# A change to a kernel

A Trainium2 kernel in Tile. Each change is traced through the code before it is run; then its result is given, and at the end why.

## The inputs

From the reference program:

~~~python
D_MODEL = 1024
BATCH = 1
SEQ = 2048
DEPTH = 2
CHUNK = 64
MIX_WIDTH = D_MODEL
ATT_HEADS = 8
ATT_HEAD_DIM = 64
ATT_WIDTH = ATT_HEADS * ATT_HEAD_DIM
LEFT_CHUNKS = 8
BAND = (LEFT_CHUNKS + 1) * CHUNK
REL_CLIP = 256
RET_HEADS = 4
RET_HEAD_DIM = 128
RET_WIDTH = RET_HEADS * RET_HEAD_DIM
SPLIT_WIDTHS = (ATT_WIDTH, ATT_WIDTH, ATT_WIDTH, ATT_WIDTH,
                RET_WIDTH, RET_WIDTH, RET_WIDTH, RET_WIDTH)
IN_WIDTH = sum(SPLIT_WIDTHS)
EPS = 1e-6
ROPE_BASE = 10000.0
NEG_INF = -1e30
kernel_name = "hybrid_chunked_attn_retention"
_drawn_inputs = setup_inputs
def setup_inputs(seed: int = 0) -> dict:
    key = jax.random.key(seed)
    kx, kg, ki, ko, kb, kf = jax.random.split(key, 6)
    x = jax.random.normal(kx, (BATCH, SEQ, D_MODEL), jnp.float32)
    positions = jnp.arange(SEQ, dtype=jnp.int32)
    norm_gain = 1.0 + 0.02 * jax.random.normal(kg, (DEPTH, D_MODEL), jnp.float32)
    w_in = jax.random.normal(ki, (DEPTH, D_MODEL, IN_WIDTH), jnp.float32) * D_MODEL ** -0.5
    w_out = jax.random.normal(ko, (DEPTH, MIX_WIDTH, D_MODEL), jnp.float32) * MIX_WIDTH ** -0.5
    rel_bias = 0.1 * jax.random.normal(kb, (DEPTH, ATT_HEADS, 2 * REL_CLIP + 1), jnp.float32)
    final_gain = 1.0 + 0.02 * jax.random.normal(kf, (D_MODEL,), jnp.float32)
    return {"x": x, "positions": positions, "norm_gain": norm_gain, "w_in": w_in,
            "w_out": w_out, "rel_bias": rel_bias, "final_gain": final_gain}
def setup_inputs(seed=0):
    import zlib
    import numpy as np
    out = dict(_drawn_inputs(seed))
    spreads = {}
    factors = {'rel_bias': 8.0, 'final_gain': 2.703}
    for name, (base, spread) in spreads.items():
        noise = np.random.default_rng([zlib.crc32(name.encode()), seed]).standard_normal(out[name].shape)
        drawn = base * np.exp(spread * noise) if base else spread * noise
        out[name] = __import__('jax').numpy.asarray(drawn.astype(out[name].dtype))
    for name, factor in factors.items():
        out[name] = (out[name] * factor).astype(out[name].dtype)
    return out
~~~

## The kernel

This version passes the check below. Parts that the changes do not touch are left out, as marked.

~~~python
from contextlib import ExitStack
import concourse.bass as bass
import concourse.tile as tile
from concourse import mybir
from concourse.masks import make_identity
from concourse._compat import with_exitstack
F16 = mybir.dt.float16
BF16 = mybir.dt.bfloat16
F32 = mybir.dt.float32
I32 = mybir.dt.int32
AF = mybir.ActivationFunctionType
ALU = mybir.AluOpType
AX = mybir.AxisListType
PSUM = bass.MemoryType.PSUM
DRAM = bass.MemoryType.DRAM
P = 128
EPS = 1e-6
SQRT_HALF_PI = 1.5707963267948966
RELW = 767
NEG = -1e20
@with_exitstack
def hybrid_trunk(ctx: ExitStack, tc: tile.TileContext, x, pos, gain, w_in, w_out, rel, fgain,
                 invf, dmask, dcol, out):
    nc = tc.nc
    SEQ, D = x.shape
    DEPTH = w_in.shape[0]
    KT = D // P
    NT = SEQ // P
    NS = SEQ // 512
    NSW = 4
    act, dve, pool, pe, sp = nc.scalar, nc.vector, nc.gpsimd, nc.tensor, nc.sync
    cp = ctx.enter_context(tc.tile_pool(name="cp", bufs=1))
    b1 = ctx.enter_context(tc.tile_pool(name="b1", bufs=1))
    b2 = ctx.enter_context(tc.tile_pool(name="b2", bufs=2))
    b3 = ctx.enter_context(tc.tile_pool(name="b3", bufs=3))
    hp = ctx.enter_context(tc.tile_pool(name="hp", bufs=NS))
    w4 = ctx.enter_context(tc.tile_pool(name="w4", bufs=5))
    gp = ctx.enter_context(tc.tile_pool(name="gp", bufs=5))
    dp = ctx.enter_context(tc.tile_pool(name="dp", bufs=1, space=DRAM))
    psD = ctx.enter_context(tc.tile_pool(name="psD", bufs=2, space=PSUM))
    psS = ctx.enter_context(tc.tile_pool(name="psS", bufs=1, space=PSUM))
    psR = ctx.enter_context(tc.tile_pool(name="psR", bufs=2, space=PSUM))
    warm = cp.tile([P, 1], F32, tag="warm", name="warm")
    pool.memset(warm, 0.0)
    act.activation(warm, warm, AF.Exp)
    ones = cp.tile([P, P], BF16, tag="ones", name="ones")
    pool.memset(ones, 1.0)
    ident = cp.tile([P, P], F32, tag="ident", name="ident")
    make_identity(nc, ident)
    mhalf = cp.tile([P, 1], F32, tag="mhalf", name="mhalf")
    pool.memset(mhalf, -0.5)
    gsb = cp.tile([P, DEPTH * KT], F32, tag="gsb", name="gsb")
    invf_sb = cp.tile([P, 1], F32, tag="invf", name="invf_sb")
    msk = cp.tile([P, 4, P], F32, tag="msk", name="msk")
    dcs = cp.tile([P, 12], F32, tag="dcs", name="dcs")
    y_d = [dp.tile([P, D], F32, tag=f"y_d{t}", name=f"y_d{t}") for t in range(NT)]
    x_d = [dp.tile([P, D], F32, tag=f"x_d{t}", name=f"x_d{t}") for t in range(NT)]
    tab_d = [dp.tile([2, P, 512], F32, tag=f"tab{n}", name=f"tab{n}") for n in range(NS)]
    TWO_PI = 6.283185307179586
    P1 = TWO_PI * 4096.0
    PA, PB, PC, PD = 25600.0, 134.0, 1.921875, 84.0 / 16384.0
    PE_ = P1 - PA - PB - PC - PD
    QA = 6.28125
    QB = round((TWO_PI - QA) * 2.0 ** 21) / 2.0 ** 21
    QC = TWO_PI - QA - QB
    MAGIC = 12582912.0
    PI_CL = 3.14159250259399414
    def tables(n):
        T = n
        pi = b1.tile([P, 256], I32, tag="raw", name=f"pi{n}")
        for hf in range(2):
            o = n * 512 + hf * 256
            sp.dma_start(pi[hf * 64:(hf + 1) * 64, :], pos[None, o:o + 256].to_broadcast([64, 256]))
        wk = w4.tile([P, 4, 256], F32, tag="w4", name=f"rtw{T}")
        ang, k, r, k2 = (wk[:, i, :] for i in range(4))
        dve.tensor_copy(ang, pi)
        dve.tensor_scalar(ang, ang, invf_sb[:, 0:1], None, op0=ALU.mult)
        def rnd(dst, src, mul):
            dve.tensor_scalar(dst, src, mul, MAGIC, op0=ALU.mult, op1=ALU.add)
            dve.tensor_scalar(dst, dst, -MAGIC, None, op0=ALU.add)
        def sub(dst, kk, c):
            dve.scalar_tensor_tensor(out=dst, in0=kk, scalar=-c, in1=dst, op0=ALU.mult, op1=ALU.add)
        rnd(k, ang, 1.0 / P1)
        for c in (PA, PB, PC):
            sub(ang, k, c)
        yield
        dve.scalar_tensor_tensor(out=r, in0=k, scalar=-(PD + PE_), in1=ang, op0=ALU.mult, op1=ALU.add)
        rnd(k2, r, 1.0 / TWO_PI)
        sub(ang, k2, QA)
        sub(ang, k, PD)
        sub(ang, k2, QB)
        sub(ang, k, PE_)
        sub(ang, k2, QC)
        yield
        dve.tensor_scalar(ang, ang, PI_CL, -PI_CL, op0=ALU.min, op1=ALU.max)
        dve.tensor_scalar(k, ang, SQRT_HALF_PI, -TWO_PI, op0=ALU.is_gt, op1=ALU.mult)
        dve.scalar_tensor_tensor(out=k, in0=ang, scalar=SQRT_HALF_PI, in1=k, op0=ALU.add, op1=ALU.add)
        dve.tensor_scalar(k, k, PI_CL, -PI_CL, op0=ALU.min, op1=ALU.max)
        act.activation(r, ang, AF.Sin)
        act.activation(k2, k, AF.Sin)
        dve.tensor_scalar(ang, r, -1.0, None, op0=ALU.mult)
        yield
        for hf in range(2):
            sl = slice(hf * 64, hf * 64 + 64)
            cs = slice(hf * 256, hf * 256 + 256)
            sp.dma_start(tab_d[n][0, 0:64, cs], k2[sl, :])
            sp.dma_start(tab_d[n][0, 64:128, cs], k2[sl, :])
            sp.dma_start(tab_d[n][1, 0:64, cs], ang[sl, :])
            sp.dma_start(tab_d[n][1, 64:128, cs], r[sl, :])
        tab_done[0] = True
        yield
    def pow2_scale(mx, lo, nm):
        e = b2.tile([P, 1], I32, tag="p2e", name=f"e{nm}")
        s = b2.tile([P, 1], I32, tag="p2s", name=f"s{nm}", bufs=8)
        i = b2.tile([P, 1], I32, tag="p2i", name=f"i{nm}", bufs=24)
# ... lines 116 to 121 left out
    def mul_cols(tag, a, b, c, nm, bufs=4):
        t_ = b2.tile([P, 1], F32, tag=tag, name=f"{tag}{nm}", bufs=bufs)
        if b is None:
            pool.tensor_scalar(t_, a, c, None, op0=ALU.mult)
        else:
            pool.tensor_scalar(t_, a, c, None, op0=ALU.mult)
            pool.tensor_tensor(t_, t_, b, op=ALU.mult)
        return t_
    hT = {}
    def rms(xt, scale, nm, on_dve=False):
        sq = w4.tile([P, D], F32, tag="w4", name=f"sq{nm}")
        ss = b2.tile([P, 1], F32, tag="ss", name=f"ss{nm}")
        if on_dve:
            dve.tensor_tensor_reduce(out=sq, in0=xt, in1=xt, scale=1.0, scalar=0.0, op0=ALU.mult, op1=ALU.add,
                                     accum_out=ss)
        else:
            act.activation(sq, xt, AF.Square, accum_out=ss)
        dve.tensor_scalar(ss, ss, 1.0 / (D * scale * scale), EPS / (scale * scale), op0=ALU.mult, op1=ALU.add)
        rs = b2.tile([P, 1], F32, tag="rs", name=f"rs{nm}")
        pool.tensor_tensor(rs, ss, mhalf, op=ALU.pow)
        return rs, sq
    def norm(l, t, xt, on_dve=False):
        n, a = divmod(t, 4)
        if a == 0:
            hT[l, n] = (hp.tile([P, KT, 512], F16, tag="hTh", name=f"hTh{l}_{n}"),
                        hp.tile([P, KT, 512], F16, tag="hTl", name=f"hTl{l}_{n}"))
        hh, hl = hT[l, n]
        rs, xr = rms(xt, 1024.0, f"n{l}_{t}", on_dve)
        act.activation(xr, xt, AF.Copy, scale=rs[:, 0:1])
        yield
        transpose_split(xr, hh[:, :, a * P:(a + 1) * P], hl[:, :, a * P:(a + 1) * P], f"n{l}_{t}")
        yield
    def transpose_split(src, dh, dl, nm):
        pt = psS.tile([P, KT, P], F32, tag="pt", name=f"pt{nm}")
        for kt in range(KT):
            pe.transpose(pt[:, kt, :], src[:, kt * P:(kt + 1) * P], ident)
        act.activation(dh, pt, AF.Copy)
        dve.tensor_tensor(dl, pt, dh, op=ALU.subtract)
    TSEC = (0, 1, 4, 5)
    VSEC = (2, 6, 3, 7)
    def load_sec(src, nm):
        st = w4.tile([P, KT, P], F32, tag="w4", name=f"st{nm}")
        sp.dma_start(st, src.rearrange("(k p) c -> p k c", p=P))
        return st
    def gained(st, l, on_dve=False):
        eng = dve if on_dve else pool
        eng.tensor_tensor(st, st, gsb[:, l * KT:(l + 1) * KT, None].to_broadcast([P, KT, P]), op=ALU.mult)
    def absmax(st, nm):
        m1 = b2.tile([P, 1], F32, tag="m1", name=f"m1{nm}", bufs=4)
        dve.tensor_reduce(m1, st.rearrange("p k c -> p (k c)"), axis=AX.X, op=ALU.max, apply_absolute_value=True)
        return m1
    def allsum(m1, nm):
        mb = b2.tile([P, 1], BF16, tag="mb", name=f"mb{nm}")
        dve.tensor_copy(mb, m1)
        ps = psR.tile([P, 512], F32, tag="small", name=f"ms{nm}")
        pe.matmul(ps[:, 0:1], ones, mb, start=True, stop=True)
        m2 = b2.tile([P, 1], F32, tag="m2", name=f"m2{nm}")
        dve.tensor_scalar(m2, ps[:, 0:1], 2.0 ** -20, None, op0=ALU.max)
        return m2
    def convert(st, dh, dl, s_):
        act.activation(dh, st, AF.Copy, scale=s_[:, 0:1])
        yield
        dve.scalar_tensor_tensor(out=dl, in0=st, scalar=s_[:, 0:1], in1=dh, op0=ALU.mult, op1=ALU.subtract)
        yield
    class Grp:
        tdone = 0
        vdone = 0
    def prep_T(l, s, g):
        nm = f"T{l}_{s}"
        g.h = b3.tile([P, 4, KT, P], F16, tag="wh", name=f"wh{nm}")
        g.l = b3.tile([P, 4, KT, P], F16, tag="wl", name=f"wl{nm}")
        sv, iv = [None] * 4, [None] * 4
        c0 = s * P
        sts = [load_sec(w_in[l, :, TSEC[0] * 512 + c0:TSEC[0] * 512 + c0 + P], f"{nm}0")]
        yield
        for j in range(4):
            if j < 3:
                o = TSEC[j + 1] * 512 + c0
                sts.append(load_sec(w_in[l, :, o:o + P], f"{nm}{j + 1}"))
            gained(sts[j], l, (l, s, j) == (0, 0, 0))
            yield
            m1 = absmax(sts[j], f"{nm}{j}")
            yield
            yield
            m = allsum(m1, f"{nm}{j}")
            sv[j], iv[j] = pow2_scale(m, None, f"{nm}{j}")
            yield from convert(sts[j], g.h[:, j], g.l[:, j], sv[j])
            g.tdone = j + 1
            if j == 1:
                g.negc = mul_cols("negc", iv[0], iv[1], -(2.0 ** 9), nm)
                g.cinv = mul_cols("cinv", sv[0], sv[1], 2.0 ** -9, nm)
            if j == 2:
                g.urq = mul_cols("urq", iv[2], None, 2.0 ** -10, nm)
            if j == 3:
                g.urk = mul_cols("urk", iv[3], None, 2.0 ** -10, nm)
    def prep_V(l, s, g):
        nm = f"V{l}_{s}"
        g.vh = b3.tile([P, KT, 512], F16, tag="wh", name=f"wh{nm}")
        g.vl = b3.tile([P, KT, 512], F16, tag="wl", name=f"wl{nm}")
        c0 = s * P
        sts = []
        def ld(j):
            o = VSEC[j] * 512 + c0
            sts.append(load_sec(w_in[l, :, o:o + P], f"{nm}{j}"))
        def cv(j, s_):
            return convert(sts[j], g.vh[:, :, j * P:(j + 1) * P], g.vl[:, :, j * P:(j + 1) * P], s_)
        ld(0)
        ld(1)
        yield
        iv = [None] * 3
        for j in range(2):
            gained(sts[j], l)
            yield
            m1 = absmax(sts[j], f"{nm}{j}")
            yield
            yield
            m = allsum(m1, f"{nm}{j}")
            sv, iv[j] = pow2_scale(m, None, f"{nm}{j}")
            yield from cv(j, sv)
            ld(2 + j)
        gained(sts[2], l)
        m2 = absmax(sts[2], f"{nm}2")
        yield
        gained(sts[3], l)
        m3 = absmax(sts[3], f"{nm}3")
        dve.tensor_tensor(m2, m2, m3, op=ALU.max)
        yield
        yield
        m = allsum(m2, f"{nm}2")
        sv, iv[2] = pow2_scale(m, None, f"{nm}2")
        g.urv = mul_cols("urv", iv[1], None, 2.0 ** -10, nm)
        g.ugh = mul_cols("ugh", iv[2], None, 2.0 ** -11, nm)
        g.ka = mul_cols("ka", iv[0], iv[2], 2.0 ** -19, nm)
        gk = mul_cols("gqk", iv[2], dcs[:, 4 + s:5 + s], 2.0 ** -11, nm)
        dve.tensor_tensor(gk, gk, gk, op=ALU.mult)
        dve.reciprocal(gk, gk)
        g.ra = mul_cols("ra", gk, dcs[:, 8 + s:9 + s], 1.0, nm)
        g.re = mul_cols("re", gk, None, EPS, nm)
        yield from cv(2, sv)
        yield from cv(3, sv)
        g.vdone = 4
    def prep_Omax(l, go):
        nm = f"O{l}"
        mm = b2.tile([P, 1], F32, tag="omax", name=f"omax{nm}")
        st = load_sec(w_out[l, :, 0:P], f"{nm}m0")
        for j in range(KT):
            yield
            m1 = absmax(st, f"{nm}m{j}")
            if j + 1 < KT:
                st = load_sec(w_out[l, :, (j + 1) * P:(j + 2) * P], f"{nm}m{j + 1}")
            if j == 0:
                dve.tensor_copy(mm, m1)
            else:
                dve.tensor_tensor(mm, mm, m1, op=ALU.max)
        yield
        yield
        m = allsum(mm, nm)
        sv, iv = pow2_scale(m, None, nm)
        go.os = b2.tile([P, 1], F32, tag="o_s", name=f"o_s{l}")
        go.oi = b2.tile([P, 1], F32, tag="o_i", name=f"o_i{l}")
# ... lines 282 to 284 left out
    def prep_O(l, c, g, go):
        nm = f"O{l}_{c}"
        g.vh = b3.tile([P, KT, 512], F16, tag="wh", name=f"wh{nm}")
        g.vl = b3.tile([P, KT, 512], F16, tag="wl", name=f"wl{nm}")
        sts = [load_sec(w_out[l, :, c * 512:c * 512 + P], f"{nm}0")]
        yield
        for j in range(4):
            if j < 3:
                o = c * 512 + (j + 1) * P
                sts.append(load_sec(w_out[l, :, o:o + P], f"{nm}{j + 1}"))
            yield from convert(sts[j], g.vh[:, :, j * P:(j + 1) * P], g.vl[:, :, j * P:(j + 1) * P], go.os)
    toep = {}
    def bias_scratch(l, s):
        for hh in range(2):
            h = 2 * s + hh
            d = dp.tile([P * RELW], F32, tag=f"toep{l}_{h}", name=f"toep{l}_{h}")
            sp.dma_start(d.rearrange("(p w) -> p w", w=RELW),
                         rel[l * 8 + h:l * 8 + h + 1, :].to_broadcast([P, RELW]))
            toep[l, h] = d
        yield
    def bias_tiles(l, s, g):
        g.bias = []
        for hh in range(2):
            h = 2 * s + hh
            bt = b3.tile([P, 640], F32, tag="bias", name=f"bias{l}_{h}")
            sp.dma_start(bt, toep[l, h][127:127 + P * (RELW - 1)].rearrange("(p w) -> p w", w=RELW - 1)[:, 0:640])
            pool.memset(bt[0:64, 576:640], NEG)
            pool.memset(bt[64:128, 0:64], NEG)
            dve.tensor_scalar(bt, bt, g.cinv[:, 0:1], None, op0=ALU.mult)
            g.bias.append(bt)
            yield
    ring = {}
    class St:
        pass
    def dense_T(l, s, n, g, st):
        hh, hl = hT[l, n]
        nm = f"{l}_{s}_{n}"
        st.tabc = b1.tile([P, 512], F32, tag="tabc", name=f"tabc{nm}")
        st.tabs = b1.tile([P, 512], F32, tag="tabs", name=f"tabs{nm}")
        for j in range(4):
# ... lines 325 to 329 left out
            ps = psD.tile([P, 512], F32, tag="dense", name=f"dT{nm}_{j}")
# ... lines 331 to 348 left out
            if j == 0:
                st.q = b2.tile([P, 2, 512], F16, tag="q", name=f"q{nm}")
                qh = b1.tile([P, 512], F16, tag="qh", name=f"qh{nm}")
                ql = b1.tile([P, 512], F16, tag="ql", name=f"ql{nm}")
# ... lines 353 to 358 left out
            elif j == 1:
                st.k = b3.tile([P, 2, 512], F16, tag="k", name=f"k{nm}")
                st.kl = b3.tile([P, 512], F16, tag="kl", name=f"kl{nm}")
                kh = b1.tile([P, 512], F16, tag="qh", name=f"kh{nm}")
# ... lines 363 to 367 left out
            else:
                u = g.urq if j == 2 else g.urk
                raw = b1.tile([P, 512], F32, tag="raw", name=f"raw{nm}_{j}")
                swp = b1.tile([P, 512], F32, tag="swp", name=f"swp{nm}_{j}")
                rot = b2.tile([P, 512], F32, tag=f"rot{j}", name=f"rot{nm}_{j}")
                act.activation(raw, ps, AF.Copy, scale=u[:, 0:1])
                sp.dma_start(swp[0:64, :], raw[64:128, :])
                sp.dma_start(swp[64:128, :], raw[0:64, :])
                pool.tensor_tensor(rot, raw, st.tabc, op=ALU.mult)
                pool.tensor_tensor(swp, swp, st.tabs, op=ALU.mult)
                dve.tensor_tensor(rot, rot, swp, op=ALU.add)
                if j == 2:
                    st.rq = rot
                else:
                    st.rk = rot
            yield
    def dense_V(l, s, n, g, st):
        hh, hl = hT[l, n]
        nm = f"{l}_{s}_{n}"
        st.vh = b3.tile([P, 4, P], F16, tag="vh", name=f"vh{nm}")
        st.vl = b3.tile([P, 4, P], F16, tag="vl", name=f"vl{nm}")
        st.rv, st.g = [], []
        while g.vdone < 4:
            pull(1)
        for a in range(4):
            ps = psD.tile([P, 512], F32, tag="dense", name=f"dV{nm}_{a}")
# ... lines 394 to 400 left out
            rv = gp.tile([P, P], F32, tag="rv", name=f"rv{nm}_{a}")
            gt = gp.tile([P, 256], F32, tag="gt", name=f"gt{nm}_{a}")
# ... lines 403 to 411 left out
    def attention(l, s, n, g, st, prev):
        units = []
        for a in range(4):
            for hx in range(2):
                units.append((a, hx))
        ya = {}
        pend = None
        def qk(a, hx):
            u = St()
            u.a, u.hx = a, hx
            nm = f"{l}_{s}_{n}_{a}_{hx}"
            u.nm = nm
            w1 = (4 - a) * P if n > 0 else 0
            w2 = (a + 1) * P
            u.W = w1 + w2
            base = 512 - w1
            S = psS.tile([P, 1024], F32, tag="S", name=f"S{nm}")
            cs = slice(a * P, (a + 1) * P)
            pieces = []
            if w1:
                pieces.append((prev, a * P, 512, base))
            pieces.append((st, 0, w2, 512))
            r = slice(hx * 64, hx * 64 + 64)
            for (q_, c0, c1, o) in pieces:
                pe.matmul(S[:, o:o + c1 - c0], st.q[:, hx, cs], q_.k[:, hx, c0:c1], start=True, stop=False)
            for (q_, c0, c1, o) in pieces:
                pe.matmul(S[:, o:o + c1 - c0], st.q[r, hx, cs], q_.kl[r, c0:c1], start=False, stop=True)
            sb = b1.tile([P, 640], F32, tag="sb", name=f"sb{nm}")
            nm_ = b2.tile([P, 1], F32, tag="nmx", name=f"nmx{nm}")
            dve.tensor_tensor_reduce(out=sb[:, 0:u.W], in0=S[:, base:512 + w2], in1=g.bias[hx][:, 640 - u.W:640],
                                     scale=g.negc[:, 0:1], scalar=3.0e38, op0=ALU.add, op1=ALU.min, accum_out=nm_)
            u.p = b2.tile([P, 640], F32, tag="p", name=f"p{nm}")
            u.l = b2.tile([P, 1], F32, tag="l", name=f"l{nm}")
            act.activation(u.p[:, 0:u.W], sb[:, 0:u.W], AF.Exp, bias=nm_[:, 0:1], scale=-1.0, accum_out=u.l)
            return u
        def tp(u):
            nb = u.W // P
            pt = psS.tile([P, KT, P], F32, tag="pt", name=f"pt{u.nm}")
            for b in range(nb):
                pe.transpose(pt[:, b, :], u.p[:, b * P:(b + 1) * P], ident)
            u.ph = b2.tile([P, 5, P], F16, tag="ph", name=f"ph{u.nm}")
            u.pl = b2.tile([P, 5, P], F16, tag="pl", name=f"pl{u.nm}")
            act.activation(u.ph[:, 0:nb, :], pt[:, 0:nb, :], AF.Copy, scale=2.0 ** 14)
            dve.scalar_tensor_tensor(out=u.pl[:, 0:nb, :], in0=pt[:, 0:nb, :], scalar=2.0 ** 14, in1=u.ph[:, 0:nb, :],
                                     op0=ALU.mult, op1=ALU.subtract)
            u.r = b2.tile([P, 1], F32, tag="rl", name=f"rl{u.nm}")
            dve.reciprocal(u.r, u.l)
            dve.tensor_tensor(u.r, u.r, g.ka, op=ALU.mult)
        def pv(u):
            nb = u.W // P
            t = 4 * n + u.a
            o = psR.tile([P, 512], F32, tag="small", name=f"o{u.nm}")
            vs = slice(u.hx * 64, u.hx * 64 + 64)
            for b in range(nb):
                tk = t - nb + 1 + b
                q_ = st if tk // 4 == n else prev
                a_ = tk % 4
                pe.matmul(o[:, 0:64], u.ph[:, b, :], q_.vh[:, a_, vs], start=(b == 0), stop=False)
                pe.matmul(o[:, 0:64], u.ph[:, b, :], q_.vl[:, a_, vs], start=False, stop=False)
                pe.matmul(o[:, 0:64], u.pl[:, b, :], q_.vh[:, a_, vs], start=False, stop=(b == nb - 1))
            if u.hx == 0:
                ya[u.a] = b2.tile([P, P], F32, tag="ya", name=f"ya{u.nm}")
            y = ya[u.a]
            dve.scalar_tensor_tensor(out=y[:, vs], in0=o[:, 0:64], scalar=u.r[:, 0:1], in1=st.g[u.a][:, vs],
                                     op0=ALU.mult, op1=ALU.mult)
            if u.hx == 1:
                sp.dma_start(y_d[t][:, s * P:(s + 1) * P], y)
        ret = retention(l, s, n, g, st)
        for i, (a, hx) in enumerate(units):
            u = qk(a, hx)
            yield
            if pend is not None:
                pv(pend)
            if i % 2 == 1:
                next(ret, None)
            yield
            tp(u)
            if i % 2 == 0:
                next(ret, None)
            pend = u
            yield
        pv(pend)
        yield
    def retention(l, s, n, g, st):
        for a in range(4):
# ... lines 497 to 500 left out
            r1 = psR.tile([P, 512], F32, tag="small", name=f"r1{nm}")
            pe.matmul(r1[:, 0:P], st.rk[:, cs], st.rq[:, cs], start=True, stop=True)
            dT = b1.tile([P, P], F32, tag="dT", name=f"dT{nm}")
            if not last:
                pe.transpose(r1[:, P:2 * P], st.rk[:, cs], ident)
                kt_ = b1.tile([P, P], F32, tag="ktok", name=f"ktok{nm}")
# ... lines 507 to 509 left out
            r2 = psR.tile([P, 512], F32, tag="small", name=f"r2{nm}")
# ... lines 511 to 513 left out
            if not last:
                pe.matmul(r2[:, P:2 * P], kt_, st.rv[a], start=True, stop=True)
                ns = b2.tile([P, P], F32, tag="state", name=f"state{nm}")
# ... lines 517 to 522 left out
            ss = b2.tile([P, 1], F32, tag="rss", name=f"rss{nm}")
            sq = b1.tile([P, P], F32, tag="rsq", name=f"rsq{nm}")
            act.activation(sq, r2[:, 0:P], AF.Square, accum_out=ss)
            dve.tensor_scalar(ss, ss, g.ra[:, 0:1], g.re[:, 0:1], op0=ALU.mult, op1=ALU.add)
            pool.tensor_tensor(ss, ss, mhalf, op=ALU.pow)
            y = b2.tile([P, P], F32, tag="yr", name=f"yr{nm}")
            dve.scalar_tensor_tensor(out=y, in0=r2[:, 0:P], scalar=ss[:, 0:1], in1=st.g[a][:, P:256],
                                     op0=ALU.mult, op1=ALU.mult)
            sp.dma_start(y_d[t][:, 512 + s * P:512 + (s + 1) * P], y)
            yield
    def y_load(l, t):
        u = St()
        u.nm = f"y{l}_{t}"
        u.t = t
        u.y = w4.tile([P, D], F32, tag="w4", name=f"yy{u.nm}")
        sp.dma_start(u.y, y_d[t])
        return u
    def x_load(l, u):
        u.x = w4.tile([P, D], F32, tag="w4", name=f"xx{u.nm}")
        sp.dma_start(u.x, x[u.t * P:(u.t + 1) * P, :] if l == 0 else x_d[u.t])
    def y_scale(u, go):
        m = b2.tile([P, 1], F32, tag="ym", name=f"ym{u.nm}")
        dve.tensor_reduce(m, u.y, axis=AX.X, op=ALU.max, apply_absolute_value=True)
        sy, iy = pow2_scale(m, 2.0 ** -80, u.nm)
        act.activation(u.y, u.y, AF.Copy, scale=sy[:, 0:1])
        u.sc = b2.tile([P, 1], F32, tag="osc", name=f"osc{u.nm}")
        dve.tensor_tensor(u.sc, iy, go.oi, op=ALU.mult)
    def y_split(u):
        u.h = b1.tile([P, KT, P], F16, tag=("raw", "tabc")[u.t % 2], name=f"yh{u.nm}")
        u.lo = b1.tile([P, KT, P], F16, tag=("swp", "tabs")[u.t % 2], name=f"yl{u.nm}")
        transpose_split(u.y, u.h, u.lo, u.nm)
    def wout(l, go, gc, us):
        pnorm = None
        for t in range(NT):
            u = us[t]
            for i in range(6):
                c = i // 3
                if i == 0 and t + 1 < NT:
                    y_scale(us[t + 1], go)
                if i == 1 and pnorm is not None:
                    next(pnorm)
                if i == 1 and t + 1 < NT:
                    x_load(l, us[t + 1])
                if i == 3 and t + 1 < NT:
                    y_split(us[t + 1])
                if i == 4 and t + 2 < NT:
                    us.append(y_load(l, t + 2))
                if i == 5 and pnorm is not None:
                    next(pnorm)
                if i % 3 == 0:
                    ps = psD.tile([P, 512], F32, tag="dense", name=f"dO{l}_{t}_{c}")
                for m in range(8 * (i % 3), 8 * (i % 3) + 8):
                    kt, w = divmod(m, 3)
                    h_, w_ = ((u.h, gc[c].vh), (u.h, gc[c].vl), (u.lo, gc[c].vh))[w]
                    pe.matmul(ps, h_[:, kt, :], w_[:, kt, :], start=(m == 0), stop=(m == 23))
                if i % 3 == 2:
                    xs = u.x[:, c * 512:(c + 1) * 512]
                    dve.scalar_tensor_tensor(out=xs, in0=ps, scalar=u.sc[:, 0:1], in1=xs, op0=ALU.mult, op1=ALU.add)
                if i < 5:
                    yield
            if l + 1 < DEPTH:
                sp.dma_start(x_d[t], u.x)
                pnorm = norm(l + 1, t, u.x)
            else:
                rs, sq = rms(u.x, 1.0, f"f{t}")
                dve.scalar_tensor_tensor(out=sq, in0=u.x, scalar=rs[:, 0:1], in1=ring["fg"], op0=ALU.mult, op1=ALU.mult)
                sp.dma_start(out[t * P:(t + 1) * P, :], sq)
            yield
        if pnorm is not None:
            for _ in pnorm:
                pass
        yield
    bg = []
    def push(gen, steps):
        bg.append([gen, steps])
    def pull(k):
        for _ in range(k):
            while bg:
                try:
                    next(bg[0][0])
                    bg[0][1] -= 1
                    break
                except StopIteration:
                    bg.pop(0)
    def drain(gen):
        for _ in gen:
            pass
    groups = {}
    def grp(l, s):
        if (l, s) not in groups:
            groups[l, s] = Grp()
        return groups[l, s]
    def run(gen, att, thirds):
        left = thirds
        for _ in gen:
            if att[0] is not None and next(att[0], att) is att:
                att[0] = None
            todo = sum(max(b[1], 0) for b in bg)
            if todo == 0 and bg:
                todo = 1
            pull(-(-todo // max(left, 1)))
            left -= 1
    tab_done = [False]
    def norms_from_input(ts):
        for t in ts:
            xt = w4.tile([P, D], F32, tag="w4", name=f"xin{t}")
            sp.dma_start(xt, x[t * P:(t + 1) * P, :])
            yield from norm(0, t, xt)
    xa = b3.tile([P, 2, D], F32, tag="wh", name="xa")
    xb = b3.tile([P, 2, D], F32, tag="wl", name="xb")
    xs0 = [xa[:, 0, :], xa[:, 1, :], xb[:, 0, :], xb[:, 1, :]]
    sp.dma_start(xs0[0], x[0:P, :])
    g00 = grp(0, 0)
    pT = prep_T(0, 0, g00)
    next(pT)
    sp.dma_start(gsb, gain)
    for t in range(1, 4):
        sp.dma_start(xs0[t], x[t * P:(t + 1) * P, :])
    n0 = norm(0, 0, xs0[0], True)
    next(n0)
    next(pT)
    next(pT)
    next(pT)
    next(n0)
    for _ in range(3):
        next(pT)
    sp.dma_start(invf_sb, invf)
    sp.dma_start(msk, dmask)
    sp.dma_start(dcs, dcol)
    def start():
        for t in range(1, 4):
            yield from norm(0, t, xs0[t], True)
        yield
    states = {}
    st0 = St()
    states[0, 0, 0] = st0
    d0 = dense_T(0, 0, 0, g00, st0)
    next(d0)
    next(d0)
    sg = start()
    for t in range(1, 4):
        next(sg)
        next(sg)
        next(d0)
    push(pT, 15)
    push(prep_V(0, 0, g00), 18)
    push(tables(0), 4)
    push(bias_scratch(0, 0), 1)
    push(bias_tiles(0, 0, g00), 2)
    for n in range(1, NS):
        push(norms_from_input(range(4 * n, 4 * n + 4)), 8)
        push(tables(n), 4)
    att = [None]
    for l in range(DEPTH):
        gO = [Grp(), Grp()]
        go = Grp()
        for s in range(NSW):
            g = grp(l, s)
            for n in range(NS):
# ... lines 682 to 688 left out
                if n == 0 and not first:
                    push(bias_scratch(l, s), 1)
                    push(bias_tiles(l, s, g), 2)
                if n == min(1, NS - 1):
                    if s + 1 < NSW:
                        push(prep_T(l, s + 1, grp(l, s + 1)), 21)
                    else:
                        push(prep_O(l, 0, gO[0], go), 9)
                if n == min(2, NS - 1) and s == 0:
                    push(prep_Omax(l, go), 11)
                run(dT, att, 24)
                if n == NS - 1:
                    if s + 1 < NSW:
                        push(prep_V(l, s + 1, grp(l, s + 1)), 18)
                    else:
                        push(prep_O(l, 1, gO[1], go), 9)
                run(dense_V(l, s, n, g, st), att, 12)
                if att[0] is not None:
                    drain(att[0])
                att = [attention(l, s, n, g, st, states.get((l, s, n - 1)))]
        pull(1000)
        if l + 1 < DEPTH:
            push(prep_T(l + 1, 0, grp(l + 1, 0)), 21)
        else:
            ring["fg"] = b3.tile([P, D], F32, tag="wh", name="fg")
            sp.dma_start(ring["fg"], fgain.to_broadcast([P, D]))
        us = [y_load(l, 0)]
        x_load(l, us[0])
        us.append(y_load(l, 1))
        y_scale(us[0], go)
        y_split(us[0])
        run(wout(l, go, gO, us), att, 6 * NT)
        pull(1000)
        if l + 1 < DEPTH:
            push(prep_V(l + 1, 0, grp(l + 1, 0)), 18)
def _consts():
    import numpy as np
    i64 = np.arange(64, dtype=np.float32)
    lin = i64 * np.float32(1.0 / 63.0)
    lin[-1] = 1.0
    inv = np.float32(1.0) / (10000.0 ** lin.astype(np.float64)).astype(np.float32)
    invf = np.concatenate([inv, inv]).astype(np.float32)[:, None]
    g = 1.0 - 2.0 ** (-5.0 - np.arange(4, dtype=np.float64))
    sc = 128.0 ** -0.5
    j = np.arange(128)[:, None]
    i = np.arange(128)[None, :]
    dmask = np.zeros((128, 4, 128))
    dcol = np.zeros((128, 12))
    p = np.arange(128)
    for h in range(4):
        m = g[h] ** (np.abs(i - j) - (i + 1.0)) * sc
        dmask[:, h] = np.where(j // 64 <= i // 64, m, 0.0)
        dcol[:, h] = g[h] ** (127.0 - p) * sc
        dcol[:, 4 + h] = g[h] ** (p + 1.0)
        dcol[:, 8 + h] = g[h] ** (2.0 * (p + 1.0)) / 128.0
    return invf, dmask.astype(np.float32), dcol.astype(np.float32)
# ... lines 745 to 758 left out
def kernel(**inputs):
# ... lines 760 to 766 left out
    for name, a in arrays_of(inputs).items():
        arrays[f"in_{name}_dram"] = a
        args.append(nc.dram_tensor(f"in_{name}_dram", a.shape, _mybir.dt.from_np(a.dtype), kind="ExternalInput").ap())
    shape = arrays["in_x_dram"].shape
    args.append(nc.dram_tensor("out_0_dram", shape, _mybir.dt.from_np(_np.dtype("float32")), kind="ExternalOutput").ap())
# ... lines 772 to 776 left out
~~~

## The check

Each version is built for the chip and then run in the instruction-level simulator with its race detector on. The run must end, and the outputs must be finite and agree with the reference within bounds. A version can fail by a data race, a semaphore race, a deadlock, NaN or inf, wrong values, a read of memory that it has not written, or a refusal by the build. The simulator fills memory that was never written with NaN and refuses most reads of bytes that still belong to an earlier tile. Tile gives a tile its slot at its first write; tiles of one tag take their slots in the order in which the code first writes them, while other ready work may be reordered; a deadlock over slots is found when the kernel is built.

## Change 1, to the kernel above

~~~diff
--- before.py
+++ after.py
@@ -29,6 +29,7 @@
     NS = SEQ // 512
     NSW = 4
     act, dve, pool, pe, sp = nc.scalar, nc.vector, nc.gpsimd, nc.tensor, nc.sync
+    E = mybir.EngineType
     cp = ctx.enter_context(tc.tile_pool(name="cp", bufs=1))
     b1 = ctx.enter_context(tc.tile_pool(name="b1", bufs=1))
     b2 = ctx.enter_context(tc.tile_pool(name="b2", bufs=2))
@@ -40,6 +41,7 @@
     psD = ctx.enter_context(tc.tile_pool(name="psD", bufs=2, space=PSUM))
     psS = ctx.enter_context(tc.tile_pool(name="psS", bufs=1, space=PSUM))
     psR = ctx.enter_context(tc.tile_pool(name="psR", bufs=2, space=PSUM))
+    ctx.enter_context(tc.manual_schedule(engines={E.PE, E.DVE, E.Activation, E.Pool}))
     warm = cp.tile([P, 1], F32, tag="warm", name="warm")
     pool.memset(warm, 0.0)
     act.activation(warm, warm, AF.Exp)
@@ -128,79 +130,102 @@
             pool.tensor_tensor(t_, t_, b, op=ALU.mult)
         return t_
     hT = {}
-    def rms(xt, scale, nm, on_dve=False):
-        sq = w4.tile([P, D], F32, tag="w4", name=f"sq{nm}")
+    def rms(xt, scale, nm, junk, on_dve=False):
         ss = b2.tile([P, 1], F32, tag="ss", name=f"ss{nm}")
         if on_dve:
-            dve.tensor_tensor_reduce(out=sq, in0=xt, in1=xt, scale=1.0, scalar=0.0, op0=ALU.mult, op1=ALU.add,
+            dve.tensor_tensor_reduce(out=junk, in0=xt, in1=xt, scale=1.0, scalar=0.0, op0=ALU.mult, op1=ALU.add,
                                      accum_out=ss)
         else:
-            act.activation(sq, xt, AF.Square, accum_out=ss)
+            act.activation(junk, xt, AF.Square, accum_out=ss)
         dve.tensor_scalar(ss, ss, 1.0 / (D * scale * scale), EPS / (scale * scale), op0=ALU.mult, op1=ALU.add)
         rs = b2.tile([P, 1], F32, tag="rs", name=f"rs{nm}")
         pool.tensor_tensor(rs, ss, mhalf, op=ALU.pow)
-        return rs, sq
-    def norm(l, t, xt, on_dve=False):
+        return rs
+    def norm(l, t, xt, xr, psum, on_dve=False):
         n, a = divmod(t, 4)
         if a == 0:
             hT[l, n] = (hp.tile([P, KT, 512], F16, tag="hTh", name=f"hTh{l}_{n}"),
                         hp.tile([P, KT, 512], F16, tag="hTl", name=f"hTl{l}_{n}"))
         hh, hl = hT[l, n]
-        rs, xr = rms(xt, 1024.0, f"n{l}_{t}", on_dve)
+        nm = f"n{l}_{t}"
+        if xr is None:
+            rs = rms(xt, 1024.0, nm, psS.tile([P, D], F32, tag=psum, name=f"pj{nm}"), on_dve)
+            xr = xt
+        else:
+            rs = rms(xt, 1024.0, nm, xr, on_dve)
+        yield
         act.activation(xr, xt, AF.Copy, scale=rs[:, 0:1])
         yield
-        transpose_split(xr, hh[:, :, a * P:(a + 1) * P], hl[:, :, a * P:(a + 1) * P], f"n{l}_{t}")
-        yield
-    def transpose_split(src, dh, dl, nm):
-        pt = psS.tile([P, KT, P], F32, tag="pt", name=f"pt{nm}")
+        pt = psS.tile([P, KT, P], F32, tag=psum, name=f"pt{nm}")
+        transpose_split(xr, hh[:, :, a * P:(a + 1) * P], hl[:, :, a * P:(a + 1) * P], pt)
+        yield
+    def transpose_split(src, dh, dl, pt):
         for kt in range(KT):
             pe.transpose(pt[:, kt, :], src[:, kt * P:(kt + 1) * P], ident)
         act.activation(dh, pt, AF.Copy)
         dve.tensor_tensor(dl, pt, dh, op=ALU.subtract)
     TSEC = (0, 1, 4, 5)
     VSEC = (2, 6, 3, 7)
-    def load_sec(src, nm):
-        st = w4.tile([P, KT, P], F32, tag="w4", name=f"st{nm}")
-        sp.dma_start(st, src.rearrange("(k p) c -> p k c", p=P))
-        return st
-    def gained(st, l, on_dve=False):
+    def load_sec(src, nm, halves=False):
+        v = src.rearrange("(k p) c -> p k c", p=P)
+        if not halves:
+            st = w4.tile([P, KT, P], F32, tag="w4", name=f"st{nm}")
+            sp.dma_start(st, v)
+            return [(st, 0, KT)]
+        h = KT // 2
+        st = [b2.tile([P, h, P], F32, tag=("rot2", "rot3")[i], name=f"st{nm}_{i}") for i in range(2)]
+        for i in range(2):
+            sp.dma_start(st[i], v[:, i * h:(i + 1) * h, :])
+        return [(st[i], i * h, (i + 1) * h) for i in range(2)]
+    def gained(sts, l, on_dve=False):
         eng = dve if on_dve else pool
-        eng.tensor_tensor(st, st, gsb[:, l * KT:(l + 1) * KT, None].to_broadcast([P, KT, P]), op=ALU.mult)
-    def absmax(st, nm):
-        m1 = b2.tile([P, 1], F32, tag="m1", name=f"m1{nm}", bufs=4)
-        dve.tensor_reduce(m1, st.rearrange("p k c -> p (k c)"), axis=AX.X, op=ALU.max, apply_absolute_value=True)
-        return m1
-    def allsum(m1, nm):
-        mb = b2.tile([P, 1], BF16, tag="mb", name=f"mb{nm}")
+        for (st, k0, k1) in sts:
+            eng.tensor_tensor(st, st, gsb[:, l * KT + k0:l * KT + k1, None].to_broadcast([P, k1 - k0, P]), op=ALU.mult)
+    def absmax(sts, nm):
+        m1 = b2.tile([P, len(sts)], F32, tag="m1", name=f"m1{nm}", bufs=4)
+        for i, (st, k0, k1) in enumerate(sts):
+            dve.tensor_reduce(m1[:, i:i + 1], st.rearrange("p k c -> p (k c)"), axis=AX.X, op=ALU.max,
+                              apply_absolute_value=True)
+        if len(sts) == 2:
+            dve.tensor_tensor(m1[:, 0:1], m1[:, 0:1], m1[:, 1:2], op=ALU.max)
+        return m1[:, 0:1]
+    def lowp(m1, nm):
+        mb = b2.tile([P, 1], BF16, tag="mb", name=f"mb{nm}", bufs=4)
         dve.tensor_copy(mb, m1)
+        return mb
+    def allsum(mb, nm):
         ps = psR.tile([P, 512], F32, tag="small", name=f"ms{nm}")
         pe.matmul(ps[:, 0:1], ones, mb, start=True, stop=True)
         m2 = b2.tile([P, 1], F32, tag="m2", name=f"m2{nm}")
         dve.tensor_scalar(m2, ps[:, 0:1], 2.0 ** -20, None, op0=ALU.max)
         return m2
-    def convert(st, dh, dl, s_):
-        act.activation(dh, st, AF.Copy, scale=s_[:, 0:1])
-        yield
-        dve.scalar_tensor_tensor(out=dl, in0=st, scalar=s_[:, 0:1], in1=dh, op0=ALU.mult, op1=ALU.subtract)
+    def convert(sts, dh, dl, s_):
+        for (st, k0, k1) in sts:
+            act.activation(dh[:, k0:k1, :], st, AF.Copy, scale=s_[:, 0:1])
+        yield
+        for (st, k0, k1) in sts:
+            dve.scalar_tensor_tensor(out=dl[:, k0:k1, :], in0=st, scalar=s_[:, 0:1], in1=dh[:, k0:k1, :],
+                                     op0=ALU.mult, op1=ALU.subtract)
         yield
     class Grp:
         tdone = 0
         vdone = 0
-    def prep_T(l, s, g):
+    def prep_T(l, s, g, halves=False):
         nm = f"T{l}_{s}"
         g.h = b3.tile([P, 4, KT, P], F16, tag="wh", name=f"wh{nm}")
         g.l = b3.tile([P, 4, KT, P], F16, tag="wl", name=f"wl{nm}")
         sv, iv = [None] * 4, [None] * 4
         c0 = s * P
-        sts = [load_sec(w_in[l, :, TSEC[0] * 512 + c0:TSEC[0] * 512 + c0 + P], f"{nm}0")]
+        sts = [load_sec(w_in[l, :, TSEC[0] * 512 + c0:TSEC[0] * 512 + c0 + P], f"{nm}0", halves)]
         yield
         for j in range(4):
             if j < 3:
                 o = TSEC[j + 1] * 512 + c0
-                sts.append(load_sec(w_in[l, :, o:o + P], f"{nm}{j + 1}"))
+                sts.append(load_sec(w_in[l, :, o:o + P], f"{nm}{j + 1}", halves))
             gained(sts[j], l, (l, s, j) == (0, 0, 0))
             yield
-            m1 = absmax(sts[j], f"{nm}{j}")
+            yield
+            m1 = lowp(absmax(sts[j], f"{nm}{j}"), f"{nm}{j}")
             yield
             yield
             m = allsum(m1, f"{nm}{j}")
@@ -232,7 +257,8 @@
         for j in range(2):
             gained(sts[j], l)
             yield
-            m1 = absmax(sts[j], f"{nm}{j}")
+            yield
+            m1 = lowp(absmax(sts[j], f"{nm}{j}"), f"{nm}{j}")
             yield
             yield
             m = allsum(m1, f"{nm}{j}")
@@ -240,11 +266,15 @@
             yield from cv(j, sv)
             ld(2 + j)
         gained(sts[2], l)
+        yield
+        yield
         m2 = absmax(sts[2], f"{nm}2")
-        yield
         gained(sts[3], l)
+        yield
+        yield
         m3 = absmax(sts[3], f"{nm}3")
         dve.tensor_tensor(m2, m2, m3, op=ALU.max)
+        m2 = lowp(m2, f"{nm}2")
         yield
         yield
         m = allsum(m2, f"{nm}2")
@@ -273,6 +303,7 @@
                 dve.tensor_copy(mm, m1)
             else:
                 dve.tensor_tensor(mm, mm, m1, op=ALU.max)
+        mm = lowp(mm, nm)
         yield
         yield
         m = allsum(mm, nm)
@@ -306,14 +337,26 @@
         g.bias = []
         for hh in range(2):
             h = 2 * s + hh
-            bt = b3.tile([P, 640], F32, tag="bias", name=f"bias{l}_{h}")
+            bt = b3.tile([P, 640], F32, tag="bias", name=f"bias{l}_{h}", bufs=4)
             sp.dma_start(bt, toep[l, h][127:127 + P * (RELW - 1)].rearrange("(p w) -> p w", w=RELW - 1)[:, 0:640])
             pool.memset(bt[0:64, 576:640], NEG)
             pool.memset(bt[64:128, 0:64], NEG)
             dve.tensor_scalar(bt, bt, g.cinv[:, 0:1], None, op0=ALU.mult)
             g.bias.append(bt)
             yield
-    ring = {}
+    ring = {"pend": None}
+    deferred = []
+    def later(k, fn):
+        deferred.append([k, fn])
+    def tick():
+        due = []
+        for d in deferred:
+            d[0] -= 1
+            if d[0] <= 0:
+                due.append(d)
+        for d in due:
+            deferred.remove(d)
+            d[1]()
     class St:
         pass
     def dense_T(l, s, n, g, st):
@@ -373,9 +416,13 @@
                 act.activation(raw, ps, AF.Copy, scale=u[:, 0:1])
                 sp.dma_start(swp[0:64, :], raw[64:128, :])
                 sp.dma_start(swp[64:128, :], raw[0:64, :])
-                pool.tensor_tensor(rot, raw, st.tabc, op=ALU.mult)
-                pool.tensor_tensor(swp, swp, st.tabs, op=ALU.mult)
-                dve.tensor_tensor(rot, rot, swp, op=ALU.add)
+                def mul(rot=rot, raw=raw, swp=swp):
+                    pool.tensor_tensor(rot, raw, st.tabc, op=ALU.mult)
+                    pool.tensor_tensor(swp, swp, st.tabs, op=ALU.mult)
+                def add(rot=rot, swp=swp):
+                    dve.tensor_tensor(rot, rot, swp, op=ALU.add)
+                later(1, mul)
+                later(3, add)
                 if j == 2:
                     st.rq = rot
                 else:
@@ -415,7 +462,6 @@
             for hx in range(2):
                 units.append((a, hx))
         ya = {}
-        pend = None
         def qk(a, hx):
             u = St()
             u.a, u.hx = a, hx
@@ -440,7 +486,7 @@
             nm_ = b2.tile([P, 1], F32, tag="nmx", name=f"nmx{nm}")
             dve.tensor_tensor_reduce(out=sb[:, 0:u.W], in0=S[:, base:512 + w2], in1=g.bias[hx][:, 640 - u.W:640],
                                      scale=g.negc[:, 0:1], scalar=3.0e38, op0=ALU.add, op1=ALU.min, accum_out=nm_)
-            u.p = b2.tile([P, 640], F32, tag="p", name=f"p{nm}")
+            u.p = b1.tile([P, 640], F32, tag="p", name=f"p{nm}")
             u.l = b2.tile([P, 1], F32, tag="l", name=f"l{nm}")
             act.activation(u.p[:, 0:u.W], sb[:, 0:u.W], AF.Exp, bias=nm_[:, 0:1], scale=-1.0, accum_out=u.l)
             return u
@@ -449,14 +495,14 @@
             pt = psS.tile([P, KT, P], F32, tag="pt", name=f"pt{u.nm}")
             for b in range(nb):
                 pe.transpose(pt[:, b, :], u.p[:, b * P:(b + 1) * P], ident)
-            u.ph = b2.tile([P, 5, P], F16, tag="ph", name=f"ph{u.nm}")
-            u.pl = b2.tile([P, 5, P], F16, tag="pl", name=f"pl{u.nm}")
+            u.ph = b1.tile([P, 5, P], F16, tag="ph", name=f"ph{u.nm}")
+            u.pl = b1.tile([P, 5, P], F16, tag="pl", name=f"pl{u.nm}")
+            u.r = b2.tile([P, 1], F32, tag="rl", name=f"rl{u.nm}")
+            dve.reciprocal(u.r, u.l)
+            dve.tensor_tensor(u.r, u.r, g.ka, op=ALU.mult)
             act.activation(u.ph[:, 0:nb, :], pt[:, 0:nb, :], AF.Copy, scale=2.0 ** 14)
             dve.scalar_tensor_tensor(out=u.pl[:, 0:nb, :], in0=pt[:, 0:nb, :], scalar=2.0 ** 14, in1=u.ph[:, 0:nb, :],
                                      op0=ALU.mult, op1=ALU.subtract)
-            u.r = b2.tile([P, 1], F32, tag="rl", name=f"rl{u.nm}")
-            dve.reciprocal(u.r, u.l)
-            dve.tensor_tensor(u.r, u.r, g.ka, op=ALU.mult)
         def pv(u):
             nb = u.W // P
             t = 4 * n + u.a
@@ -480,18 +526,16 @@
         for i, (a, hx) in enumerate(units):
             u = qk(a, hx)
             yield
-            if pend is not None:
-                pv(pend)
+            if ring["pend"] is not None:
+                ring["pend"]()
             if i % 2 == 1:
                 next(ret, None)
             yield
             tp(u)
             if i % 2 == 0:
                 next(ret, None)
-            pend = u
-            yield
-        pv(pend)
-        yield
+            ring["pend"] = lambda u=u: pv(u)
+            yield
     def retention(l, s, n, g, st):
         for a in range(4):
             t = 4 * n + a
@@ -525,10 +569,12 @@
             act.activation(sq, r2[:, 0:P], AF.Square, accum_out=ss)
             dve.tensor_scalar(ss, ss, g.ra[:, 0:1], g.re[:, 0:1], op0=ALU.mult, op1=ALU.add)
             pool.tensor_tensor(ss, ss, mhalf, op=ALU.pow)
-            y = b2.tile([P, P], F32, tag="yr", name=f"yr{nm}")
-            dve.scalar_tensor_tensor(out=y, in0=r2[:, 0:P], scalar=ss[:, 0:1], in1=st.g[a][:, P:256],
-                                     op0=ALU.mult, op1=ALU.mult)
-            sp.dma_start(y_d[t][:, 512 + s * P:512 + (s + 1) * P], y)
+            def fin(t=t, a=a, r2=r2, ss=ss, nm=nm):
+                y = b2.tile([P, P], F32, tag="yr", name=f"yr{nm}")
+                dve.scalar_tensor_tensor(out=y, in0=r2[:, 0:P], scalar=ss[:, 0:1], in1=st.g[a][:, P:256],
+                                         op0=ALU.mult, op1=ALU.mult)
+                sp.dma_start(y_d[t][:, 512 + s * P:512 + (s + 1) * P], y)
+            later(1, fin)
             yield
     def y_load(l, t):
         u = St()
@@ -550,7 +596,15 @@
     def y_split(u):
         u.h = b1.tile([P, KT, P], F16, tag=("raw", "tabc")[u.t % 2], name=f"yh{u.nm}")
         u.lo = b1.tile([P, KT, P], F16, tag=("swp", "tabs")[u.t % 2], name=f"yl{u.nm}")
-        transpose_split(u.y, u.h, u.lo, u.nm)
+        transpose_split(u.y, u.h, u.lo, psS.tile([P, KT, P], F32, tag="pt", name=f"pt{u.nm}"))
+    def final(t, xt):
+        junk = psS.tile([P, D], F32, tag="S", name=f"fj{t}")
+        rs = rms(xt, 1.0, f"f{t}", junk)
+        yield
+        dve.scalar_tensor_tensor(out=xt, in0=xt, scalar=rs[:, 0:1], in1=ring["fg"], op0=ALU.mult, op1=ALU.mult)
+        sp.dma_start(out[t * P:(t + 1) * P, :], xt)
+        yield
+        yield
     def wout(l, go, gc, us):
         pnorm = None
         for t in range(NT):
@@ -559,7 +613,10 @@
                 c = i // 3
                 if i == 0 and t + 1 < NT:
                     y_scale(us[t + 1], go)
-                if i == 1 and pnorm is not None:
+                if i == 1 and ring["pend"] is not None and ring["att_done"]:
+                    ring["pend"]()
+                    ring["pend"] = None
+                if i in (1, 3) and pnorm is not None:
                     next(pnorm)
                 if i == 1 and t + 1 < NT:
                     x_load(l, us[t + 1])
@@ -582,11 +639,9 @@
                     yield
             if l + 1 < DEPTH:
                 sp.dma_start(x_d[t], u.x)
-                pnorm = norm(l + 1, t, u.x)
+                pnorm = norm(l + 1, t, u.x, None, "S")
             else:
-                rs, sq = rms(u.x, 1.0, f"f{t}")
-                dve.scalar_tensor_tensor(out=sq, in0=u.x, scalar=rs[:, 0:1], in1=ring["fg"], op0=ALU.mult, op1=ALU.mult)
-                sp.dma_start(out[t * P:(t + 1) * P, :], sq)
+                pnorm = final(t, u.x)
             yield
         if pnorm is not None:
             for _ in pnorm:
@@ -597,6 +652,7 @@
         bg.append([gen, steps])
     def pull(k):
         for _ in range(k):
+            assert bg or k > 100
             while bg:
                 try:
                     next(bg[0][0])
@@ -615,19 +671,24 @@
     def run(gen, att, thirds):
         left = thirds
         for _ in gen:
+            tick()
             if att[0] is not None and next(att[0], att) is att:
                 att[0] = None
+            ring["att_done"] = att[0] is None
             todo = sum(max(b[1], 0) for b in bg)
             if todo == 0 and bg:
                 todo = 1
-            pull(-(-todo // max(left, 1)))
+            if bg:
+                pull(-(-todo // max(left, 1)))
             left -= 1
     tab_done = [False]
     def norms_from_input(ts):
         for t in ts:
             xt = w4.tile([P, D], F32, tag="w4", name=f"xin{t}")
             sp.dma_start(xt, x[t * P:(t + 1) * P, :])
-            yield from norm(0, t, xt)
+            sq = w4.tile([P, D], F32, tag="w4", name=f"sq{t}")
+            yield
+            yield from norm(0, t, xt, sq, "pt")
     xa = b3.tile([P, 2, D], F32, tag="wh", name="xa")
     xb = b3.tile([P, 2, D], F32, tag="wl", name="xb")
     xs0 = [xa[:, 0, :], xa[:, 1, :], xb[:, 0, :], xb[:, 1, :]]
@@ -638,20 +699,20 @@
     sp.dma_start(gsb, gain)
     for t in range(1, 4):
         sp.dma_start(xs0[t], x[t * P:(t + 1) * P, :])
-    n0 = norm(0, 0, xs0[0], True)
+    n0 = norm(0, 0, xs0[0], w4.tile([P, D], F32, tag="w4", name="sqp0"), "pt", True)
     next(n0)
-    next(pT)
-    next(pT)
-    next(pT)
     next(n0)
-    for _ in range(3):
+    for _ in range(4):
+        next(pT)
+    next(n0)
+    while g00.tdone < 1:
         next(pT)
     sp.dma_start(invf_sb, invf)
     sp.dma_start(msk, dmask)
     sp.dma_start(dcs, dcol)
     def start():
         for t in range(1, 4):
-            yield from norm(0, t, xs0[t], True)
+            yield from norm(0, t, xs0[t], w4.tile([P, D], F32, tag="w4", name=f"sqp{t}"), ("pt", "S")[t % 2], True)
         yield
     states = {}
     st0 = St()
@@ -663,14 +724,15 @@
     for t in range(1, 4):
         next(sg)
         next(sg)
+        next(sg)
         next(d0)
-    push(pT, 15)
-    push(prep_V(0, 0, g00), 18)
+    push(pT, 17)
+    push(prep_V(0, 0, g00), 22)
     push(tables(0), 4)
     push(bias_scratch(0, 0), 1)
     push(bias_tiles(0, 0, g00), 2)
     for n in range(1, NS):
-        push(norms_from_input(range(4 * n, 4 * n + 4)), 8)
+        push(norms_from_input(range(4 * n, 4 * n + 4)), 16)
         push(tables(n), 4)
     att = [None]
     for l in range(DEPTH):
@@ -691,7 +753,7 @@
                     push(bias_tiles(l, s, g), 2)
                 if n == min(1, NS - 1):
                     if s + 1 < NSW:
-                        push(prep_T(l, s + 1, grp(l, s + 1)), 21)
+                        push(prep_T(l, s + 1, grp(l, s + 1)), 25)
                     else:
                         push(prep_O(l, 0, gO[0], go), 9)
                 if n == min(2, NS - 1) and s == 0:
@@ -699,7 +761,7 @@
                 run(dT, att, 24)
                 if n == NS - 1:
                     if s + 1 < NSW:
-                        push(prep_V(l, s + 1, grp(l, s + 1)), 18)
+                        push(prep_V(l, s + 1, grp(l, s + 1)), 22)
                     else:
                         push(prep_O(l, 1, gO[1], go), 9)
                 run(dense_V(l, s, n, g, st), att, 12)
@@ -707,9 +769,7 @@
                     drain(att[0])
                 att = [attention(l, s, n, g, st, states.get((l, s, n - 1)))]
         pull(1000)
-        if l + 1 < DEPTH:
-            push(prep_T(l + 1, 0, grp(l + 1, 0)), 21)
-        else:
+        if l + 1 == DEPTH:
             ring["fg"] = b3.tile([P, D], F32, tag="wh", name="fg")
             sp.dma_start(ring["fg"], fgain.to_broadcast([P, D]))
         us = [y_load(l, 0)]
@@ -717,10 +777,14 @@
         us.append(y_load(l, 1))
         y_scale(us[0], go)
         y_split(us[0])
-        run(wout(l, go, gO, us), att, 6 * NT)
+        wo = wout(l, go, gO, us)
+        run((next(wo) for _ in range(30)), att, 30)
+        if l + 1 < DEPTH:
+            push(prep_T(l + 1, 0, grp(l + 1, 0), True), 25)
+        run(wo, att, 6 * NT - 30)
         pull(1000)
         if l + 1 < DEPTH:
-            push(prep_V(l + 1, 0, grp(l + 1, 0)), 18)
+            push(prep_V(l + 1, 0, grp(l + 1, 0)), 22)
 def _consts():
     import numpy as np
     i64 = np.arange(64, dtype=np.float32)
~~~

### Trace

1. Hunks in order.
 - `E` alias and `tc.manual_schedule` over PE, DVE, Activation and Pool.
 - `rms` takes `junk`; `norm` takes `xr` and `psum`, yields three times, may use PSUM tags "pt"/"S"; `transpose_split` takes `pt`.
 - `load_sec` returns a list and may use `rot2`/`rot3`; `gained`, `absmax` and `convert` loop over it; `lowp` splits out `mb` (4 buffers).
 - `prep_T`, `prep_V` and `prep_Omax` get extra yields and `lowp`.
 - `bias` gets 4 slots; `ring["pend"]`, `deferred`, `later` and `tick` appear.
 - `dense_T` defers `mul` and `add`; `p`, `ph`, `pl` drop to 1 slot; `rl` is computed earlier.
 - The last `pv` of an attention moves to the next one or to `wout`; retention defers `fin`.
 - `final`, an in-place norm in `wout`, an assert in `pull`, new step counts, and `prep_T(l+1)` pushed after 30 steps.

2. Fixed engine order makes a slot wait dangerous: a writer waiting for a reader that stands behind it on the queues is a cycle. Each tag is checked for that below.

3. `ph`, `pl`, `p`, one slot each. The order per unit is `qk(i)`, `ring["pend"]()` (that is `pv(i-1)`), `tp(i)`. `p` is written in `qk(i+1)` after the transposes of `tp(i)`; `ph` is written in `tp(i)` after the matmuls of `pv(i-1)`. For i=0 of the next attention the pending call is unit 7 of the previous one, still before `tp(0)`. This closes. `rl` has two slots and at most two live tiles.

4. Does the late `pv` meet reused operands? It reads `vh`/`vl` of n and n-1 plus `st.g[3]`. It runs at step 2 of attention n+1, in the `dense_T(n+2)` run; `dense_V(n+2)`, which reuses the `vh` slot of n-1, comes after. `gt` has 5 slots: tile 0 of `dense_V(n+2)` takes the slot of (n,3), also after that `pv`. Ordered.

5. Last attention of a layer: 8 units of 3 yields, so the 25th `next` exhausts it. The first `wout` yield (i=0) lets `run` set `att_done` False before any i=1. It turns True at iteration 25 (t=4, i=0); at t=4, i=1 `pend` runs and becomes None. `y_load(l, 15)` is issued at t=13, so the `y_d[15]` write precedes it in code. Layer 1 then starts with None, which the test handles.

6. Deferred rotation. `later(1, mul)` fires on the tick of the same `run` iteration; `add` fires on the third. For j=3 that lands in the `dense_V` run, and `st.rk` is first read in the attention after it. `tabc`, `raw` and `swp` are one-slot tags; `y_split(us[0])` comes after all twelve `dense_V` ticks. For j=2 the `add` must precede the j=3 write of `swp`; the yields inside j are left out, but the 4 sections get 12 steps, about 3 each. The startup advances `d0` five times without ticks, which stays in j=0. It closes on that budget.

7. `fin` holds `r2`, one of two "small" slots, until the next tick. Could two other "small" tiles come in between? After the retention step only `pull` runs, then a dense step. Allsums are six yields apart in `prep_T`. With attention alive the pull size is ceil(25/24)=2, ceil(22/12)=2, or less, so at most one `ms` comes, using the slot of `o`, whose reader is issued in the `pv` just before the retention step. `rss` has two slots, and retention steps are at least two iterations apart. No cycle.

8. The assert in `pull`: in `run`, k = ceil(todo/left) is at most todo, so there it trips only if a declared count exceeds the real yields. `prep_T`: 1+4·6=25. The startup takes 1, 4, then 3 until `tdone` is 1, which is 8, leaving 17 as pushed. `norms_from_input`: 4·(1+3)=16. `prep_V`: 1+12+2+2+2+4=23 against 22 declared; an under-count is harmless, since `todo == 0 and bg` pulls one at a time. `prep_O` 1+8=9. `prep_Omax` shows 10 against 11; three lines are left out and the count is unchanged. `pull(1000)` is exempt.

9. `w4`, 5 slots, in `wout`. At t+1: x(t) lives until its norm transposes at i=5, plus x(t+1), y(t+2), x(t+2) loaded at i=1, y(t+3) at i=4: five, and y(t+2) is already split at i=3. It fits because the square junk now goes to PSUM and `prep_T` halves go to `rot2`/`rot3`. Startup: st0, sqp0, st1, st2, sqp1 make five; sqp2 takes st0's or sqp0's slot, both consumed in earlier code.

10. `rot2`/`rot3`: two slots each; a half is [P,4,128] F32, 2048 bytes, like `rot`. Section j+2 loads after `convert` of j. The push follows 30 steps, after retention is exhausted. Each half gets its own column of `m1` before the max. Closed.

11. PSUM "S": `pj` [P,1024] F32 and `pt` are both 4096 bytes, as S is; each use is contiguous in code, so one slot suffices. ScalarE may write PSUM with 4-byte dtypes, as the Trainium skill's PSUM page states; `on_dve` is never set with `xr is None`. The in-place ACT copy on `u.x` follows the `x_d` DMA, a tracked WAR. `next(pnorm)` occurs at i=1, 3, 5: three yields in both `norm` and `final`, so no StopIteration escapes.

12. `bias`: two per s, so four slots hold s and s+1; with three, fixed order would be tight. Space: bias +2560 bytes, p −2560, ph and pl −1280 each; net shrinkage.

13. No fault was found. The riskiest new access is `fin` reading `r2` from a two-slot tag under fixed order; it is closed by `pull(-(-todo // max(left, 1)))` staying at two and `later(1, fin)`. The remaining doubt lies in left-out lines of `dense_T` and retention. The forecast is a pass.

Verdict before the run: it passes the check (chance of passing: 80 in 100).

### Result

The version passed the check.

## Why change 1 passed

A near version deadlocked:

~~~text
DeadlockException: Deadlock detected!
Tile bias0_3_3433 (needed by I-3434, InstDMACopy from kernel.py::344) is waiting for a slot of tag 'bias' of pool 'b3' (bufs=3); all of that tag's slots are held by bias0_0_588, bias0_1_593, bias0_2_3408.
If the tiles on a line above must be live at the same time, raise bufs= for their tag or give some of them another tag.
  line 839, in kernel: with _tile.TileContext(nc) as tc:
~~~

From that version to this one (the hunks that bear on the fault; 4 others are left out):

~~~diff
--- before.py
+++ after.py
@@ -42,5 +42,5 @@
     psS = ctx.enter_context(tc.tile_pool(name="psS", bufs=1, space=PSUM))
     psR = ctx.enter_context(tc.tile_pool(name="psR", bufs=2, space=PSUM))
-    ctx.enter_context(tc.manual_schedule(engines={E.PE, E.DVE, E.Activation, E.Pool, E.SP}))
+    ctx.enter_context(tc.manual_schedule(engines={E.PE, E.DVE, E.Activation, E.Pool}))
     warm = cp.tile([P, 1], F32, tag="warm", name="warm")
     pool.memset(warm, 0.0)
@@ -341,5 +338,5 @@
         for hh in range(2):
             h = 2 * s + hh
-            bt = b3.tile([P, 640], F32, tag="bias", name=f"bias{l}_{h}")
+            bt = b3.tile([P, 640], F32, tag="bias", name=f"bias{l}_{h}", bufs=4)
             sp.dma_start(bt, toep[l, h][127:127 + P * (RELW - 1)].rearrange("(p w) -> p w", w=RELW - 1)[:, 0:640])
             pool.memset(bt[0:64, 576:640], NEG)
~~~

The change could most easily have broken at the `bias` tag once `tc.manual_schedule` fixes the engine orders. `bias_tiles(l, s, g)` for a new `s` is pulled during `run(dT, att, 24)` at `n == 0`, while the last attention of the previous `s` is still being emitted. That attention reads `g.bias[hx]` through unit 7, and `g.bias[0]` last in unit 6. On the counts, with the left-out lines adding no pull, the second new tile comes about the fourth iteration (the last yield of `prep_V`, then `bias_scratch`, then one tile an iteration), long before.

So two old and two new tiles are live together. With `bufs=4` each has a slot, and none waits.

The near version had three. Its message says `bias0_3_3433` waits while `bias0_0_588`, `bias0_1_593` and `bias0_2_3408` hold every slot. The reads of `bias0_0` that would free one stand later in fixed order: a cycle. The message names the tag; that later readers close the cycle is read from the code.

That version also listed `E.SP`. Dropping it alone would likely not help, since `dve.tensor_scalar(bt, ...)` still precedes the old readers on DVE (not run). The starting kernel passed with three slots because its engines were not in a fixed order, so ready work could go first. Rule, from the code and the message: under fixed order a slot's release must not stand behind its next writer, or behind work that waits for that writer, on a fixed queue.

On a chip. No chip run of this version is shown, and a pass in the simulator leaves that open.

The trace in hindsight. The forecast was right. Step 12 holds the decisive line, "four slots hold s and s+1", but closes it without running the loop.

Its phrase "with three, fixed order would be tight" is too weak: the near run with three slots, SP also fixed, deadlocked. Step 13's "riskiest new access is `fin`" therefore points to the wrong place; the bias tiles were it.

The other counts recompute: 25, 8, 17, 16 and 23 yields, the 25th `next`, the `gt` distance of 5, and 2048- and 4096-byte tiles.

Step 1 is wrong that `prep_Omax` gets extra yields: the diff adds only `mm = lowp(mm, nm)` there. Step 2's "Each tag is checked" is not kept either: `wh`, `wl` and `k`, for example, are never taken up.

Steps 6, 7 and 8 leaned on left-out lines of `dense_T`, retention and `prep_Omax`. In step 8 the unchanged 11 closes nothing by itself, as the assert is new. The pass settles all three for this build and simulator run.

To carry over. When a kernel's engines are switched to a fixed order, for each tag count the tiles live where a background generator prepares the next group while the previous group's readers are still being emitted, and require that many slots or an earlier release.
